# A change to a kernel

A Trainium2 kernel in Tile. Each change is traced through the code before it is run; then its result is given, and at the end why.

## The inputs

From the reference program:

~~~python
D_MODEL = 1024
BATCH = 1
SEQ = 256
DEPTH = 2
MIX_WIDTH = 2 * D_MODEL
HEAD_DIM = 128
HGRN_WIDTH = MIX_WIDTH // 2
NSA_WIDTH = MIX_WIDTH - HGRN_WIDTH
HGRN_HEADS = HGRN_WIDTH // HEAD_DIM
NSA_HEADS = NSA_WIDTH // HEAD_DIM
NSA_KV_GROUPS = 2
NSA_HEADS_PER_GROUP = NSA_HEADS // NSA_KV_GROUPS
KV_WIDTH = NSA_KV_GROUPS * HEAD_DIM
N_BRANCHES = 3
HGRN_CHUNK = 64
CMP_BLOCK = 32
CMP_STRIDE = 16
SEL_BLOCK = 64
N_SELECT = 16
WINDOW = 512
Q_BLOCK = 128
ROPE_THETA = 500000.0
ROT_DIM = HEAD_DIM // 4
NORM_EPS = 1e-6
FORCE_SCORE = 1e4
IN_SPLITS = (HGRN_WIDTH, HGRN_WIDTH, HGRN_WIDTH, HGRN_WIDTH,
             NSA_WIDTH, KV_WIDTH, KV_WIDTH, KV_WIDTH, KV_WIDTH, KV_WIDTH, KV_WIDTH,
             NSA_HEADS * N_BRANCHES, NSA_WIDTH)
IN_COLS = sum(IN_SPLITS)
kernel_name = "hgrn2_nsa_parallel_hybrid"
_drawn_inputs = setup_inputs
def setup_inputs(seed: int = 0) -> dict:
    key = jax.random.key(seed)
    k = jax.random.split(key, 16)
    def nrm(kk, shape, scale):
        return jax.random.normal(kk, shape, jnp.float32) * scale
    L, D = CMP_BLOCK, HEAD_DIM
    return {
        "x": nrm(k[0], (BATCH, SEQ, D_MODEL), 1.0),
        "pre_norm": 1.0 + nrm(k[1], (DEPTH, D_MODEL), 0.02),
        "post_norm": 1.0 + nrm(k[2], (DEPTH, D_MODEL), 0.02),
        "w_in": nrm(k[3], (DEPTH, D_MODEL, IN_COLS), D_MODEL ** -0.5),
        "hgrn_lb_logits": nrm(k[4], (DEPTH, HGRN_WIDTH), 0.5),
        "hgrn_out_norm": 1.0 + nrm(k[5], (DEPTH, HEAD_DIM), 0.02),
        "cmp_pos_k": nrm(k[6], (DEPTH, L, D), 0.1),
        "cmp_w1_k": nrm(k[7], (DEPTH, L * D, D), (L * D) ** -0.5),
        "cmp_b1_k": nrm(k[8], (DEPTH, D), 0.01),
        "cmp_w2_k": nrm(k[9], (DEPTH, D, D), D ** -0.5),
        "cmp_pos_v": nrm(k[10], (DEPTH, L, D), 0.1),
        "cmp_w1_v": nrm(k[11], (DEPTH, L * D, D), (L * D) ** -0.5),
        "cmp_b1_v": nrm(k[12], (DEPTH, D), 0.01),
        "cmp_w2_v": nrm(k[13], (DEPTH, D, D), D ** -0.5),
        "w_out": nrm(k[14], (DEPTH, MIX_WIDTH, D_MODEL), MIX_WIDTH ** -0.5),
    }
def setup_inputs(seed=0):
    import zlib
    import numpy as np
    out = dict(_drawn_inputs(seed))
    spreads = {}
    factors = {'cmp_pos_k': 8.0, 'cmp_b1_k': 64.0, 'cmp_b1_v': 8.0}
    for name, (base, spread) in spreads.items():
        noise = np.random.default_rng([zlib.crc32(name.encode()), seed]).standard_normal(out[name].shape)
        drawn = base * np.exp(spread * noise) if base else spread * noise
        out[name] = __import__('jax').numpy.asarray(drawn.astype(out[name].dtype))
    for name, factor in factors.items():
        out[name] = (out[name] * factor).astype(out[name].dtype)
    return out
~~~

## The kernel

This version passes the check below. Parts that the changes do not touch are left out, as marked.

~~~python
import heapq
import numpy as np
from contextlib import ExitStack
import concourse.bass as bass
import concourse.tile as tile
import concourse.bacc as bacc
from concourse import mybir
from concourse.bass_utils import run_bass_kernel_spmd
F32 = mybir.dt.float32
F32R = mybir.dt.float32r
U8 = mybir.dt.uint8
BF = mybir.dt.bfloat16
AF = mybir.ActivationFunctionType
OP = mybir.AluOpType
AX = mybir.AxisListType
D = 1024
T = 256
DEPTH = 2
HD = 128
NH = 8
G = 2
KT = D // 128
NT = T // 128
NCMP = 15
RH = 16
EPS = 1e-6
NEG = -1e30
C_HQ, C_HF, C_HI, C_HZ, C_NQ = 0, 1024, 2048, 3072, 4096
C_KC, C_KS, C_KW, C_NG, C_NZ = 5120, 5632, 6144, 6656, 6680
SCALE = HD ** -0.5
LEVELS = (1, 2, 4, 8, 16, 32)
CTW = 544
SAFE = 1e-35
UW = 1072
RING = 8
LAG = 6.0
CS = (0.0, 3.0)
CP = (2.0, 3.0)
# ... lines 39 to 41 left out
LQ = 4.0
LK = 8.0
LH = 10.0
PW = 7.0
PS = 48.0
def shape_tables():
    def rope(pos, scale):
        inv = np.float32(500000.0) ** (np.float32(-2.0) * np.arange(RH, dtype=np.float32) / np.float32(32))
        ang = pos.astype(np.float32)[:, None] * inv.astype(np.float32)[None, :]
        c = np.cos(ang.astype(np.float64)).astype(np.float32)
        s = np.sin(ang.astype(np.float64)).astype(np.float32)
        return np.concatenate([c, c, -s, s], axis=1) * np.float32(scale)
    t = np.arange(T)
    j = np.arange(128)
    parts = [np.eye(128, dtype=np.float32)]
    for scale in (SCALE, 1.0):
        r = rope(t, scale)
        parts.append(r[:128])
        parts.append(r[128:])
    e = 16 * np.arange(NCMP) + 31
    rc = np.zeros((128, 64), np.float32)
    rc[:NCMP] = rope(e, 1.0)
    parts.append(rc)
    for a in range(NT):
        cm = np.where(e[None, :] <= (a * 128 + j)[:, None], 0.0, NEG)
        parts.append(np.concatenate([cm, np.full((128, 1), NEG / 10)], axis=1).astype(np.float32))
    sel = np.zeros((128, 2, 30), np.float32)
    for part in range(2):
        for a in range(2):
# ... lines 71 to 73 left out
            sel[34 * part + 32 + a, a, :] = 1.0
    parts.append(sel.reshape(128, 60))
    f = np.concatenate(parts, axis=1).astype(np.float32)
    f = np.ascontiguousarray(np.pad(f, ((0, 0), (0, CTW - f.shape[1]))))
    causal = np.where(j[None, :] <= j[:, None], 0.0, NEG).astype(np.float32)
# ... lines 79 to 81 left out
    for b in LEVELS:
        tt = np.concatenate([np.arange(x + b, x + 2 * b) for x in range(0, 128, 2 * b)])
        ms.append((j[:, None] // (2 * b) == tt[None, :] // (2 * b)) & (j[:, None] % (2 * b) < b))
    m = np.ascontiguousarray(np.concatenate(ms, axis=1).astype(np.float32))
    return f, f2, m
def build(ctx, tc, A, out):
    nc = tc.nc
    V, S, P = nc.vector, nc.scalar, nc.tensor
    cp = ctx.enter_context(tc.tile_pool(name="cp", bufs=1))
    wp = ctx.enter_context(tc.tile_pool(name="wp", bufs=1))
    sp = ctx.enter_context(tc.tile_pool(name="sp", bufs=2))
    pp = ctx.enter_context(tc.tile_pool(name="pp", bufs=1, space=bass.MemoryType.PSUM))
    def bank(tag, bufs):
        return pp.tile([128, 512], F32, name="ps_" + tag, tag=tag, bufs=bufs)
    def mmb():
        return bank("mm", 3)
    def sb_():
        return bank("s", 2)
    def tb():
        return bank("t", 2)
    def ob():
        return bank("o", 1)
    clock, heap, count = [0.0], [], [0]
    def later(lag, fn, ch):
        heapq.heappush(heap, (clock[0] + lag, count[0], ch, fn))
        count[0] += 1
    def tick(us):
        clock[0] += us
        while heap and heap[0][0] <= clock[0]:
            heapq.heappop(heap)[3]()
    def flush(*chs):
        while any(h[2] in chs for h in heap):
            due = min(h for h in heap if h[2] in chs)
            heap.remove(due)
            heapq.heapify(heap)
            due[3]()
    def quad(a, g, dt):
        return wp.tile([128, 4, 128], dt, name="q%d%d" % (a, g), tag="q%d%d" % (a, g), bufs=1)
    def slot(tag, dt=F32):
        return wp.tile([128, 1088 if tag in ("N0", "N1") else 1024], dt, name="s" + tag, tag=tag, bufs=1)
    def small(shape, nm, bufs=2):
        return sp.tile(shape, F32, name=nm, tag=nm, bufs=bufs)
    dp = ctx.enter_context(tc.tile_pool(name="dp", bufs=1, space=bass.MemoryType.DRAM))
    xs = dp.tile([T, D], F32, name="xs")
    def load_x(l, tiles=range(NT), parts=1):
        src = A["x"][0] if l == 0 else xs
        r = []
        n = D // parts
        for a in tiles:
            t = slot("B%d" % (2 + a))[:, :D]
            for q in range(parts):
                nc.sync.dma_start(out=t[:, q * n:(q + 1) * n], in_=src[a * 128:(a + 1) * 128, q * n:(q + 1) * n])
            r.append(t)
        return r
    def load_bc(tag, src, l):
        g = slot(tag)[:, :D]
        nc.sync.dma_start(out=g, in_=src[l:l + 1, :].to_broadcast([128, D]))
        return [g[:, 0:512], g[:, 512:1024]]
    def in_group(l, c0, n):
        w = A["w_in"][l].rearrange("(k p) n -> p k n", p=128)
        return [(w[:, 2 * u:2 * u + 2, c0:c0 + n], (2, n)) for u in range(KT // 2)]
    def in_pairs(l, c0):
        w = A["w_in"][l].rearrange("(k p) n -> p k n", p=128)
        return [(w[:, 4 * u:4 * u + 4, c0 + 256 * h:c0 + 256 * h + 256], (4, 256)) for h in range(2) for u in range(2)]
    def cmp_units(l, nm):
        w = A[nm][l].rearrange("(a r d) o -> d r a o", a=2, r=16)
        return [(w[:, 4 * u:4 * u + 4], (4, 2, 128)) for u in range(4)]
    def out_units(l):
        w = A["w_out"][l].rearrange("(k p) n -> p k n", p=128)
        return [(w[:, k, :], (D,)) for k in range(2 * KT)]
    plan = []
    for l in range(DEPTH):
        plan += in_group(l, C_NQ, 512) + in_group(l, C_NQ + 512, 512)
        plan += in_pairs(l, C_HF) + in_pairs(l, C_HF + 512)
# ... lines 156 to 162 left out
    class Ring:
        def __init__(self):
            self.made, self.taken, self.used = [], 0, 0
            self.split, self.lag = [], 0.0
        def convert(self, n):
            while len(self.split) < n:
                raw, hi, lo, shaped = self.made[len(self.split)]
                S.copy(out=hi, in_=raw)
                V.tensor_tensor(out=lo, in0=raw, in1=hi.bitcast(F32), op=OP.subtract)
                self.split.append((shaped(hi), shaped(lo)))
        def fill(self, n=RING):
            while len(self.made) < min(len(plan), self.used + n):
# ... lines 175 to 177 left out
                raw = wp.tile([128, UW], F32, name="raw", tag="raw", bufs=3)[:, :w]
                hi = wp.tile([128, UW], F32R, name="whi", tag="whi", bufs=RING)[:, :w]
                lo = wp.tile([128, UW], F32R, name="wlo", tag="wlo", bufs=RING)[:, :w]
                def shaped(t, dims=dims):
                    if len(dims) == 3:
                        return t.rearrange("p (a b c) -> p a b c", a=dims[0], b=dims[1])
                    if len(dims) == 2:
                        return t.rearrange("p (a b) -> p a b", a=dims[0])
                    return t
                if len(dims) == 3:
                    for a in range(dims[1]):
                        nc.sync.dma_start(out=shaped(raw)[:, :, a, :], in_=src[:, :, a, :])
                else:
                    nc.sync.dma_start(out=shaped(raw), in_=src)
                self.made.append((raw, hi, lo, shaped))
                if self.lag:
                    later(self.lag, lambda n=len(self.made): self.convert(n), "w")
                else:
                    self.convert(len(self.made))
        def take(self, n):
            self.convert(self.taken + n)
            r = self.split[self.taken:self.taken + n]
            assert len(r) == n
            self.taken += n
            return r
        def done(self, n):
            self.used += n
            self.fill()
    ct = cp.tile([128, CTW], F32, name="ct")
# ... lines 207 to 212 left out
    cm3 = cp.tile([128, 384], BF, name="cm3")
    posh = cp.tile([128, 128], F32R, name="posh")
    posl = cp.tile([128, 128], F32R, name="posl")
    colT = cp.tile([128, 32], F32, name="colT")
    lb = cp.tile([128, 2, NH], F32, name="lb")
    w2 = cp.tile([128, 2, 128], F32, name="w2")
    eps_t = cp.tile([128, 1], F32, name="eps_t")
    eps_w = cp.tile([128, 1], F32, name="eps_w")
    pat = cp.tile([128, 1024], U8, name="pat")
    mask64 = cp.tile([128, 128], U8, name="mask64")
    fl = cp.tile([128, DEPTH * 2], F32, name="fl")
    act3 = cp.tile([128, G, 96], F32, name="act3")
    pcs = cp.tile([128, 4, 96], F32, name="pcs")
    ATt = cp.tile([128, 2048], F32, name="ATt")
    AT = [ATt[:, 1024 * i:1024 * (i + 1)].rearrange("p (x t) -> p x t", x=8) for i in range(2)]
    kTh = cp.tile([128, G, 528], F32R, name="kTh")
    kTl = cp.tile([128, G, 528], F32R, name="kTl")
    def consts():
        nc.sync.dma_start(out=ct, in_=A["ct"])
    def consts2():
        rows = sp.tile([128, 128], F32, name="rows", tag="st", bufs=2)
        prow = sp.tile([128, 128], F32, name="prow", tag="st", bufs=2)
        m2 = sp.tile([128, 256], F32, name="m2", tag="st", bufs=2)
# ... lines 236 to 253 left out
        V.tensor_copy(out=posh, in_=ps[:, 0:128])
        V.tensor_tensor(out=posl, in0=ps[:, 0:128], in1=posh.bitcast(F32), op=OP.subtract)
        V.tensor_copy(out=colT, in_=ps[:, 128:160])
        V.tensor_copy(out=mask64, in_=m2[:, 128:256])
        V.tensor_copy(out=cm3[:, 128:256], in_=m2[:, 0:128])
        lower_bound()
    def lower_bound():
# ... lines 261 to 264 left out
        V.tensor_tensor(out=m, in0=z0, in1=z1, op=OP.max)
        V.tensor_tensor(out=e[:, 0, :], in0=z0, in1=m, op=OP.subtract)
        V.tensor_tensor(out=e[:, 1, :], in0=z1, in1=m, op=OP.subtract)
        S.activation(out=e, in_=e, func=AF.Exp)
        V.tensor_tensor(out=s, in0=e[:, 0, :], in1=e[:, 1, :], op=OP.add)
        V.reciprocal(out=s, in_=s)
        V.tensor_tensor(out=e, in0=e, in1=s[:, None, :].to_broadcast([128, 2, NH]), op=OP.mult)
        V.tensor_tensor(out=s, in0=e[:, 0, :], in1=e[:, 1, :], op=OP.add)
        V.tensor_tensor(out=s, in0=s, in1=e[:, 0, :], op=OP.subtract)
        V.tensor_scalar(out=lb[:, 0, :], in0=s, scalar1=0.0, scalar2=None, op0=OP.max)
        V.tensor_scalar(out=lb[:, 1, :], in0=lb[:, 0, :], scalar1=-1.0, scalar2=1.0, op0=OP.mult, op1=OP.add)
    Hhi = cp.tile([128, NT, KT, 128], F32R, name="Hhi")
    Hlo = cp.tile([128, NT, KT, 128], F32R, name="Hlo")
    N = [None, None]
    qlo = cp.tile([128, NT, NH, 128], F32R, name="qlo")
    Qh, OT = {}, {}
    vhi = cp.tile([128, NT, 2, T], F32R, name="vhi")
    vlo = cp.tile([128, NT, 2, T], F32R, name="vlo")
    vcs = cp.tile([128, G, HD], F32R, name="vcs")
    gt = cp.tile([128, NT, NH, 3], F32, name="gt")
    def rstd_of(ss, n, width, nm):
        r = small([128, width], nm)
        S.activation(out=r, in_=ss, func=AF.Sqrt, bias=eps_t, scale=1.0 / n)
        V.reciprocal(out=r, in_=r)
        return r
    def norm_in(xa, a, gpre, tag, lag):
        h = slot(tag)[:, :D]
        ss = small([128, 2], "ss")
        for q in range(2):
            S.activation(out=h[:, q * 512:(q + 1) * 512], in_=xa[:, q * 512:(q + 1) * 512], func=AF.Square,
                         accum_out=ss[:, q:q + 1])
        V.tensor_tensor(out=ss[:, 0:1], in0=ss[:, 0:1], in1=ss[:, 1:2], op=OP.add)
        r = rstd_of(ss[:, 0:1], D, 1, "r1")
        for q in range(2):
            V.scalar_tensor_tensor(out=h[:, q * 512:(q + 1) * 512], in0=xa[:, q * 512:(q + 1) * 512], scalar=r,
                                   in1=gpre[q], op0=OP.mult, op1=OP.mult)
        def turn_h():
            for q in range(2):
                ps = tb()
                for k in range(4):
                    P.transpose(out=ps[:, k * 128:(k + 1) * 128],
                                in_=h[:, (4 * q + k) * 128:(4 * q + k + 1) * 128], identity=ident)
                hi = Hhi[:, a, 4 * q:4 * q + 4, :].rearrange("p k t -> p (k t)")
                lo = Hlo[:, a, 4 * q:4 * q + 4, :].rearrange("p k t -> p (k t)")
                S.copy(out=hi, in_=ps)
                V.tensor_tensor(out=lo, in0=ps, in1=hi.bitcast(F32), op=OP.subtract)
        if lag:
            later(lag, turn_h, "n")
        else:
            turn_h()
    def mm_a(ps, un, u, a, c, n):
        for i in range(2):
            k = 2 * u + i
            hh, hl = Hhi[:, a, k, :], Hlo[:, a, k, :]
            wh, wl = (t[:, i, c:c + n] for t in un)
            P.matmul(out=ps, lhsT=hh, rhs=wh, start=k == 0, stop=False)
            P.matmul(out=ps, lhsT=hh, rhs=wl, start=False, stop=False)
            P.matmul(out=ps, lhsT=hl, rhs=wh, start=False, stop=k == KT - 1)
        tick(6 * n / 2400.0)
    def mm_b(ps, un, u, c):
        for i in range(4):
            k = 4 * u + i
            hh, hl = Hhi[:, :, k, :], Hlo[:, :, k, :]
            wh, wl = (t[:, i, c:c + 128] for t in un)
            P.matmul(out=ps, lhsT=wh, rhs=hh, start=k == 0, stop=False)
            P.matmul(out=ps, lhsT=wh, rhs=hl, start=False, stop=False)
            P.matmul(out=ps, lhsT=wl, rhs=hh, start=False, stop=k == KT - 1)
            if i % 2:
                tick(6 * 256 / 2400.0)
    def rope(dst, src, tab, n, scale, rows=128):
        t = small([128, n, 32], "rt%d" % n)[:rows]
        S.activation(out=dst[:, :, 32:], in_=src[:, :, 32:], func=AF.Copy, scale=scale)
        c = tab[:rows, None, 0:32].to_broadcast([rows, n, 32])
        s0 = tab[:rows, None, 32:48].to_broadcast([rows, n, 16])
        s1 = tab[:rows, None, 48:64].to_broadcast([rows, n, 16])
        V.tensor_tensor(out=t, in0=src[:, :, 0:32], in1=c, op=OP.mult)
        V.tensor_tensor(out=dst[:, :, 0:16], in0=src[:, :, 16:32], in1=s0, op=OP.mult)
        V.tensor_tensor(out=dst[:, :, 16:32], in0=src[:, :, 0:16], in1=s1, op=OP.mult)
        V.tensor_tensor(out=dst[:, :, 0:32], in0=dst[:, :, 0:32], in1=t, op=OP.add)
    def a_pair(ring, evac, lag):
        units, ps = [], {}
        for n in range(8 + lag):
            for a, i in ((0, n), (1, n - lag)):
                if not 0 <= i < 8:
                    continue
                if a == 0:
# ... lines 351 to 359 left out
    def b_group(ring, evac):
        for hp in range(2):
            un = ring.take(2)
            ps = mmb()
            for i in range(2):
                for u in range(2):
                    mm_b(ps[:, i * 256:(i + 1) * 256], un[u], u, i * 128)
                    if i:
                        ring.done(1)
            evac(hp, ps)
    def nq_evac(a, g, ps):
        st = sp.tile([128, 4, 128], F32, name="st", tag="st", bufs=2)
        rope(st, ps.rearrange("p (h d) -> p h d", h=4), rope_q[a], 4, SCALE)
        def turn_q():
            tp = tb()
            for h in range(4):
                P.transpose(out=tp[:, h * 128:(h + 1) * 128], in_=st[:, h, :], identity=ident)
            Qh[a, g] = quad(a, g, F32R)
            hi = Qh[a, g].rearrange("p h t -> p (h t)")
            lo = qlo[:, a, 4 * g:4 * g + 4, :].rearrange("p h t -> p (h t)")
            S.copy(out=hi, in_=tp)
            V.tensor_tensor(out=lo, in0=tp, in1=hi.bitcast(F32), op=OP.subtract)
        later(LQ, turn_q, "q")
    def nz(ring):
        for g in range(2):
            held = []
            def evac(hp, ps):
                held.append(ps)
                if hp == 0:
                    return
                flush("a%d" % g)
                for i in range(2):
                    z = small([128, 512], "st")
                    S.activation(out=z, in_=held[i], func=AF.Silu)
                    for a in range(NT):
                        ov = OT[a, g][:, 2 * i:2 * i + 2, :]
                        V.tensor_tensor(out=ov, in0=z.rearrange("p (h a t) -> p h a t", h=2, a=2)[:, :, a], in1=ov,
                                        op=OP.mult)
                if g:
                    S.activation(out=eps_w, in_=z[:, 0:1], func=AF.Sqrt, bias=eps_t, scale=0.0)
            b_group(ring, evac)
    def nsplit():
        for a in range(NT):
            for g in range(2):
                zv = OT[a, g]
                hi, lo = Hhi[:, a, 4 * g:4 * g + 4, :], Hlo[:, a, 4 * g:4 * g + 4, :]
                S.copy(out=hi, in_=zv)
                V.tensor_tensor(out=lo, in0=zv, in1=hi.bitcast(F32), op=OP.subtract)
    def kcvc(l, ring):
        kcs = []
        def evac(i, ps):
            KC = slot("N%d" % i, F32R).rearrange("p (r c) -> p r c", c=68)
            src = ps.rearrange("p (g m r) -> p g m r", g=2, r=16)
            hi = KC[:, :, 0:32].rearrange("p r (g m) -> p g m r", g=2)
            lo = KC[:, :, 34:66].rearrange("p r (g m) -> p g m r", g=2)
            for g in range(G):
                S.copy(out=hi[:, g], in_=src[:, g])
                V.tensor_tensor(out=lo[:, g], in0=src[:, g], in1=hi[:, g].bitcast(F32), op=OP.subtract)
            for c0, p_ in ((32, posh), (66, posl)):
                pv = p_[:, (2 * i + l) * 32:(2 * i + l + 1) * 32].rearrange("p (a r) -> p r a", a=2)
                V.tensor_copy(out=KC[:, :, c0:c0 + 2], in_=pv.bitcast(F32))
            kcs.append(KC)
        b_group(ring, evac)
        return kcs
    def compress(l, i, ring, KC):
        un = ring.take(4)
        yp = sb_()
        for r in range(16):
            wh, wl = (t[:, r % 4].rearrange("p a o -> p (a o)") for t in un[r // 4])
            P.matmul(out=yp[0:68, 0:256], lhsT=KC[:, r, :], rhs=wh, start=r == 0, stop=False)
            P.matmul(out=yp[0:68, 0:256], lhsT=KC[:, r, :], rhs=wl, start=False, stop=r == 15)
            if r % 4 == 3:
                ring.done(1)
# ... lines 433 to 435 left out
        S.copy(out=ys[0:68], in_=yp[0:68, 0:256])
        def sums():
            y1 = tb()
            for a in range(2):
                P.matmul(out=y1[:, 0:30], lhsT=ys[0:68, a * 128:(a + 1) * 128], rhs=sel[0:68, a, :],
                         start=a == 0, stop=a == 1)
            S.activation(out=act, in_=y1[:, 0:30], func=AF.Silu, bias=colT[:, 2 * i + l:2 * i + l + 1])
            if i:
                S.activation(out=eps_w, in_=act[:, 0:1], func=AF.Exp, scale=0.0)
                a3 = act3.rearrange("p g (c n) -> p g c n", c=3)
                S.copy(out=a3[:, :, :, 0:NCMP], in_=act.rearrange("p (g n) -> p g n", g=2)[:, :, None, :]
                       .to_broadcast([128, 2, 3, NCMP]))
            later(L2[i], second, "c")
        def second():
            y2 = tb()
            n = 96 if i else NCMP
            for g in range(G):
                lhs = act3[:, g, :] if i else act[:, g * 15:(g + 1) * 15]
                P.matmul(out=y2[0:n, g * 128:(g + 1) * 128], lhsT=lhs, rhs=w2[:, i, :], start=True, stop=True)
            y2v = y2[0:n, 0:256].rearrange("p (g d) -> p g d", g=2)
            if i:
# ... lines 457 to 459 left out
            kst = sp.tile([128, 2, 128], F32, name="kst", tag="st", bufs=2)
            rope(kst[0:NCMP], y2v, rope_c, 2, 1.0, NCMP)
            def third():
                tp = tb()
                for g in range(G):
                    P.transpose(out=tp[:, g * 128:g * 128 + NCMP], in_=kst[0:NCMP, g, :],
                                identity=ident[0:NCMP, 0:NCMP])
                split_k(256, NCMP, tp.rearrange("p (g n) -> p g n", g=4)[:, 0:2, 0:NCMP])
            later(L3, third, "c")
        later(L1[i], sums, "c")
    def split_k(o, n, src):
        S.copy(out=kTh[:, :, o:o + n], in_=src)
        V.tensor_tensor(out=kTl[:, :, o:o + n], in0=src, in1=kTh[:, :, o:o + n].bitcast(F32), op=OP.subtract)
    KOFF = ((128, 0), (272, 400))
    def keys(a, br, ps):
        kst = sp.tile([128, 2, 128], F32, name="kst", tag="st", bufs=2)
        rope(kst, ps.rearrange("p (g d) -> p g d", g=2), rope_k[a], 2, 1.0)
        def turn_k():
            tp = tb()
            for g in range(G):
                P.transpose(out=tp[:, g * 128:(g + 1) * 128], in_=kst[:, g, :], identity=ident)
            o = KOFF[br][a]
            split_k(o, 128, tp[:, 0:256].rearrange("p (g t) -> p g t", g=2))
        later(LK, turn_k, "k")
    def vals(a, br, ps):
        hi, lo = vhi[:, a, br, :], vlo[:, a, br, :]
        S.copy(out=hi, in_=ps)
        V.tensor_tensor(out=lo, in0=ps, in1=hi.bitcast(F32), op=OP.subtract)
    def kv_s(ring):
        un = ring.take(4)
        for a in range(NT):
            ps = mmb()
            for u in range(4):
                mm_a(ps, un[u], u, a, 0, 512)
                if a:
                    ring.done(1)
            keys(a, 0, ps[:, 0:256])
            vals(a, 0, ps[:, 256:512])
    def kv_w(ring):
        un = ring.take(4)
        for a in range(NT):
# ... lines 501 to 509 left out
            vals(a, 1, ps[:, 0:256])
            S.activation(out=gt[:, a].rearrange("p h b -> p (h b)"), in_=ps[:, 256:280], func=AF.Sigmoid)
    def attend(a, g):
        nk = a + 1
# ... lines 514 to 519 left out
        def scores(i):
            if i % per == 0:
                tag = (("N2",), ("N3", "B4"), ("B2",), ("B3", "B4"))[2 * g + a][i // per]
                box["P"] = slot(tag).rearrange("p (i b t) -> p i b t", i=per, b=2)
            Pm.append(box["P"][:, i % per])
            ps = sb_()
            qh, ql = Qh[a, g][:, i, :], qlo[:, a, 4 * g + i, :]
            def qk(out, k0, k1):
                P.matmul(out=out, lhsT=qh, rhs=kTh[:, g, k0:k1], start=True, stop=False)
                P.matmul(out=out, lhsT=qh, rhs=kTl[:, g, k0:k1], start=False, stop=False)
                P.matmul(out=out, lhsT=ql, rhs=kTh[:, g, k0:k1], start=False, stop=True)
            if a == 0:
                qk(ps[:, 0:272], 128, 400)
                sb = [ps[:, 0:128], ps[:, 144:272]]
                mk = [cm3[:, 128:256]] * 2
                cm = ps[:, 128:144]
            else:
                flush("k")
                qk(ps[:, 0:272], 0, 272)
# ... lines 539 to 542 left out
                cm = ps[:, 256:272]
            V.tensor_tensor(out=pc[:, i, :], in0=cm, in1=cmask[a], op=OP.add)
            for b in range(2):
                V.tensor_tensor_reduce(out=sb[b], in0=sb[b], in1=mk[b], scale=-1.0, scalar=3e38, op0=OP.add,
                                       op1=OP.min, accum_out=nm[:, i, b:b + 1])
            for b in range(2):
                S.activation(out=Pm[i][:, b, :], in_=sb[b], func=AF.Exp, bias=nm[:, i, b:b + 1], scale=-1.0,
                             accum_out=sm[:, i, 1 + b:2 + b])
        def cmp_exp():
            m = small([128, 4], "cm")
            V.tensor_reduce(out=m, in_=pc, axis=AX.X, op=OP.max)
            V.tensor_tensor(out=pc, in0=pc, in1=m[:, :, None].to_broadcast([128, 4, 16]), op=OP.subtract)
            S.activation(out=pc, in_=pc, func=AF.Exp)
        def coefs():
            V.tensor_reduce(out=sm[:, :, 0], in_=pc, axis=AX.X, op=OP.add)
            V.tensor_scalar(out=sm, in0=sm, scalar1=1e-30, scalar2=None, op0=OP.max)
            V.reciprocal(out=sm, in_=sm)
            V.tensor_tensor(out=sm, in0=sm, in1=gt[:, a, 4 * g:4 * g + 4, :], op=OP.mult)
            V.tensor_tensor(out=pc, in0=pc, in1=sm[:, :, 0:1].to_broadcast([128, 4, 16]), op=OP.mult)
# ... lines 562 to 569 left out
        def turn_c():
            box["pcT"] = sp.tile([128, 512], F32R, name="pcT", tag="st", bufs=2)
            tp = tb()
            for h in range(4):
                P.transpose(out=tp[0:96, h * 128:(h + 1) * 128], in_=pcs[:, h, :], identity=ident)
            S.copy(out=box["pcT"][0:96], in_=tp[0:96])
        def turn_p(turn, hp, k):
            PT = slot("%s%d" % ("NB"[g], turn % 2), F32R)[:, 0:1024].rearrange("p (x y) -> p x y", x=2)
            kp = nk - 1 - k
            tp = tb()
            for b in range(2):
                c = (kp if b == 0 else k) * 128
                for i in range(2):
                    P.transpose(out=tp[:, (b * 2 + i) * 128:(b * 2 + i + 1) * 128],
                                in_=Pm[2 * hp + i][:, b, c:c + 128], identity=ident)
            S.copy(out=PT[:, 0, :], in_=tp)
            V.tensor_tensor(out=PT[:, 1, :], in0=tp, in1=PT[:, 0, :].bitcast(F32), op=OP.subtract)
            PTs[hp, k] = PT
        def values(hp, k):
# ... lines 589 to 592 left out
            PT = PTs.pop((hp, k))
            if k == 0:
                P.matmul(out=oh, lhsT=vcs[0:96, g, :], rhs=box["pcT"][0:96, hp * 256:(hp + 1) * 256],
                         start=True, stop=False)
            for b in range(2):
                ph, pl = (PT[:, z, b * 256:(b + 1) * 256] for z in range(2))
                vh, vl = (t[:, k, b, g * 128:(g + 1) * 128] for t in (vhi, vlo))
                P.matmul(out=oh, lhsT=vh, rhs=ph, start=False, stop=False)
                P.matmul(out=oh, lhsT=vh, rhs=pl, start=False, stop=False)
                P.matmul(out=oh, lhsT=vl, rhs=ph, start=False, stop=(k == nk - 1 and b == 1))
            if (hp, k) == (1, nk - 1):
                OT[a, g] = quad(a, g, F32)
                S.copy(out=OT[a, g], in_=box["o"].rearrange("p (h t) -> p h t", h=4))
        soft = [lambda i=i: scores(i) for i in range(4)] + [cmp_exp, coefs]
        steps = [(hp, k) for hp in range(2) for k in range(nk)]
        late = [lambda: turn_p(0, *steps[0]), turn_c]
        for n, st in enumerate(steps):
            if n + 1 < len(steps):
                late.append(lambda m=n + 1: turn_p(m, *steps[m]))
            late.append(lambda m=n: values(*steps[m]))
        return soft, late
    def attention(wait, span):
# ... lines 615 to 617 left out
        for a, g in order + [(None, None)]:
            soft, late = attend(a, g) if a is not None else ([], [])
            ch = "a%d" % g if g is not None else None
            n = max(len(soft), len(prev))
            for i in range(n):
                if i < len(soft):
                    seq.append((1.0 if prev else 1.6, ch, soft[i]))
                if i < len(prev):
                    seq.append((1.0,) + prev[i])
            prev = [(ch, f) for f in late]
        step = span / sum(w for w, ch, f in seq)
# ... lines 629 to 631 left out
    HT = (("A0", "A1", "A2", "A3"), ("B0", "B1", "B2", "B3"))
    def hgrn_fk(l, c, ring, F, K, scaled):
        def evac(hp, ps):
            s = slice(hp * 512, hp * 512 + 512)
            S.activation(out=F[:, s], in_=ps, func=AF.Sigmoid)
            S.activation(out=K[:, s], in_=ps, func=AF.Sigmoid, scale=-1.0)
            if l > 0:
                for i in range(2):
                    h = 4 * c + 2 * hp + i
                    s1 = slice(hp * 512 + i * 256, hp * 512 + (i + 1) * 256)
                    S.activation(out=F[:, s1], in_=F[:, s1], func=AF.Identity, scale=lb[:, 1, h:h + 1],
                                 bias=lb[:, 0, h:h + 1])
                    if scaled:
                        V.tensor_scalar(out=K[:, s1], in0=K[:, s1], scalar1=lb[:, 1, h:h + 1], scalar2=None,
                                        op0=OP.mult)
        b_group(ring, evac)
    def hgrn_fast(l, c, ring):
        F, C, K, Q = (slot(t)[:, 0:1024] for t in HT[c])
        hgrn_fk(l, c, ring, F, K, False)
        fs = small([128, 8, 2, 2], "fs")
        ce = small([128, 8, 2, 2], "ce")
# ... lines 653 to 673 left out
        def forward():
            V.tensor_copy(out=fs.rearrange("p u x y -> p (u x y)"), in_=Fb[:, :, 0])
            V.memset(Fb[:, :, 0:1], 0.0)
            V.tensor_tensor_scan(out=C, data0=F, data1=pat, initial=0.0, op0=OP.mult, op1=OP.add)
        def ends():
            V.tensor_copy(out=ce.rearrange("p u x y -> p (u x y)"), in_=Cb[:, :, 31])
# ... lines 680 to 686 left out
            V.tensor_scalar(out=rc, in0=gc, scalar1=SAFE, scalar2=None, op0=OP.max)
            V.reciprocal(out=rc, in_=rc)
            okb = ok[:, :, None].to_broadcast([128, 8, 2])
            V.tensor_tensor(out=km[:, :, :, 1], in0=rc[:, 1], in1=okb, op=OP.mult)
# ... lines 691 to 697 left out
        def backward():
            V.tensor_tensor_scan(out=Q[:, 0:1023][:, ::-1], data0=F[:, 1:1024][:, ::-1],
                                 data1=K1[:, 1:1024][:, ::-1], initial=kf[:, 31:32], op0=OP.mult, op1=OP.add)
        def scale():
            V.tensor_tensor(out=K, in0=K, in1=Q, op=OP.mult)
        def refs():
            V.tensor_copy(out=base[:, :, :, 0], in_=fs[:, :, :, 0])
            V.tensor_tensor(out=base[:, :, :, 1], in0=fs[:, :, :, 0], in1=gc[:, 0], op=OP.mult)
            V.tensor_tensor(out=p64, in0=base[:, :, :, 1], in1=ce[:, :, :, 1], op=OP.mult)
            V.tensor_copy(out=mx[:, :, 0, :], in_=b4[:, :, 1, 0, :])
            V.tensor_tensor(out=mx[:, :, 1, :], in0=b4[:, :, 1, 1, :],
                            in1=p4[:, :, 1, 0:1].to_broadcast([128, 4, 2]), op=OP.mult)
            V.tensor_tensor(out=kx[:, :, 0], in0=c4[:, :, 0, 0, 1], in1=p4[:, :, 0, 1], op=OP.mult)
            V.tensor_copy(out=kx[:, :, 1], in_=c4[:, :, 0, 1, 1])
        def lower_keys():
            K4 = K.rearrange("p (h a x t) -> p h a x t", h=4, a=2, x=2)
            V.tensor_tensor(out=k64.rearrange("p (u t) -> p u t", u=8),
                            in0=K.rearrange("p (u x t) -> p u x t", u=8, x=2)[:, :, 0, :],
                            in1=ce[:, :, 0, 1:2].to_broadcast([128, 8, 64]), op=OP.mult)
            V.tensor_tensor(out=kxt.rearrange("p (h x t) -> p h x t", h=4, x=2), in0=K4[:, :, 0],
                            in1=kx[:, :, :, None].to_broadcast([128, 4, 2, 64]), op=OP.mult)
        for i, f in enumerate((forward, ends, backward, scale, refs, lower_keys)):
            later(CS[c] + CP[c] * i, f, "p%d" % c)
        def rest():
            flush("p%d" % c)
            def q_evac(hp, ps):
                s = slice(hp * 512, hp * 512 + 512)
                V.tensor_tensor(out=Q[:, s], in0=ps, in1=C[:, s], op=OP.mult)
# ... lines 726 to 728 left out
            V.tensor_tensor(out=q64.rearrange("p (u y t) -> p u y t", u=8, y=2),
                            in0=Q.rearrange("p (u x y t) -> p u x y t", u=8, x=2, y=2)[:, :, 1],
                            in1=base[:, :, 1, :, None].to_broadcast([128, 8, 2, 32]), op=OP.mult)
            V.tensor_tensor(out=qx.rearrange("p (h b t) -> p h b t", h=4, b=4),
                            in0=Q5[:, :, 1].rearrange("p h x y t -> p h (x y) t"),
                            in1=mx.rearrange("p h x y -> p h (x y)")[:, :, :, None].to_broadcast([128, 4, 4, 32]),
                            op=OP.mult)
            V.tensor_tensor(out=Qh[:, :, 0, :], in0=Qh[:, :, 0, :], in1=rf[:, :, None].to_broadcast([128, 16, 32]),
                            op=OP.mult)
            def block(hp):
                ps = sb_()
                for i in range(4):
                    b = 4 * hp + i
                    P.matmul(out=ps[:, i * 128:(i + 1) * 128], lhsT=K[:, b * 128:(b + 1) * 128],
                             rhs=Q[:, b * 128:(b + 1) * 128], start=True, stop=True)
                V.copy_predicated(out=AT[c][:, 4 * hp:4 * hp + 4, :],
                                  mask=mask64[:, None, :].to_broadcast([128, 4, 128]),
                                  data=ps.rearrange("p (i t) -> p i t", i=4))
            def level64():
                ps = sb_()
                for b in range(8):
                    P.matmul(out=ps[0:64, b * 64:(b + 1) * 64], lhsT=k64[:, b * 64:(b + 1) * 64],
                             rhs=q64[:, b * 64:(b + 1) * 64], start=True, stop=True)
                S.copy(out=AT[c][0:64, :, 64:128], in_=ps[0:64].rearrange("p (u t) -> p u t", u=8))
            for i, f in enumerate((lambda: block(0), lambda: block(1), level64, lambda: cross(kxt, qx, 128, c))):
                later(LH + 1.5 * i, f, "h%d" % c)
        return rest
    AXs = [None]
    def cross(kt, qt, st, c):
        ps = sb_()
        for i in range(4):
            P.matmul(out=ps[:, i * 128:(i + 1) * 128], lhsT=kt[:, i * st:i * st + 128],
                     rhs=qt[:, i * st:i * st + 128], start=True, stop=True)
        if c == 0:
            AXs[0] = slot("A3")
        S.copy(out=AXs[0][:, c * 512:(c + 1) * 512], in_=ps)
    def hgrn_general(l, c, ring, lm):
        Pf, qd, KS, QP = (slot(t)[:, 0:1024] for t in HT[c])
        hgrn_fk(l, c, ring, Pf, KS, True)
        def rest():
            def q_evac(hp, ps):
                s = slice(hp * 512, hp * 512 + 512)
                S.copy(out=qd[:, s], in_=ps)
                V.tensor_tensor(out=QP[:, s], in0=ps, in1=Pf[:, s], op=OP.mult)
            b_group(ring, q_evac)
            for hp in range(2):
                ps = sb_()
                for i in range(4):
                    b = 4 * hp + i
                    P.matmul(out=ps[:, i * 128:(i + 1) * 128], lhsT=KS[:, b * 128:(b + 1) * 128],
                             rhs=qd[:, b * 128:(b + 1) * 128], start=True, stop=True)
                V.tensor_tensor(out=AT[c][:, 4 * hp:4 * hp + 4, :], in0=ps.rearrange("p (i t) -> p i t", i=4),
                                in1=ident[:, None, :].to_broadcast([128, 4, 128]), op=OP.mult)
            for li, B in enumerate(LEVELS + (64,)):
                ps = sb_()
                nb = 64 // B
                qv = QP.rearrange("p (x two b) -> p x two b", two=2, b=B)
                kv_ = KS.rearrange("p (x two b) -> p x two b", two=2, b=B)
                pv = Pf.rearrange("p (x two b) -> p x two b", two=2, b=B)[:, :, :, 0:1]
                ms = 64 if B == 64 else 128
                for b in range(8):
                    P.matmul(out=ps[0:ms, b * 64:(b + 1) * 64].rearrange("p (x b) -> p x b", b=B),
                             lhsT=KS[:, b * 128:b * 128 + ms], rhs=qv[:, b * nb:(b + 1) * nb, 1, :],
                             start=True, stop=True)
                av = AT[c].rearrange("p x (n two b) -> p x n two b", two=2, b=B)[:, :, :, 1, :]
                pv4 = ps.rearrange("p (x n b) -> p x n b", x=8, b=B)
                if B == 64:
                    V.tensor_copy(out=av[0:64], in_=pv4[0:64])
                else:
                    mk = lm[:, li * 64:(li + 1) * 64].rearrange("p (n b) -> p n b", b=B)
                    V.copy_predicated(out=av, mask=mk[:, None].to_broadcast([128, 8, nb, B]), data=pv4)
                n = 1024 // (2 * B)
                V.tensor_tensor(out=qv[:, :, 1, :], in0=qv[:, :, 1, :], in1=pv[:, :, 0, :].to_broadcast([128, n, B]),
                                op=OP.mult)
                V.tensor_tensor(out=kv_[:, :, 0, :], in0=kv_[:, :, 0, :], in1=pv[:, :, 1, :].to_broadcast([128, n, B]),
                                op=OP.mult)
                if B < 64:
                    V.tensor_tensor(out=pv[:, :, 0, :], in0=pv[:, :, 0, :], in1=pv[:, :, 1, :], op=OP.mult)
            cross(KS, QP[:, 128:], 256, c)
        return rest
    def hgrn_o(l, vi):
        ax = AXs[0].rearrange("p (c i t) -> p c i t", c=2, i=4)
        ss = small([128, NT, 8], "hss")
        sq = slot("A2")
        def mix(a, c):
            o = sb_()
            for i in range(4):
                os_ = o[:, i * 128:(i + 1) * 128]
                h = 4 * c + i
                vs = slice(h * 128, (h + 1) * 128)
                if a:
                    P.matmul(out=os_, lhsT=ax[:, c, i, :], rhs=vi[0][:, vs], start=True, stop=False)
                P.matmul(out=os_, lhsT=AT[c][:, 2 * i + a, :], rhs=vi[a][:, vs], start=a == 0, stop=True)
            ov = AT[c].rearrange("p (i x) t -> p i x t", x=2)[:, :, a, :]
            S.copy(out=ov, in_=o.rearrange("p (i t) -> p i t", i=4))
            for i in range(4):
                S.activation(out=sq[:, i * 128:(i + 1) * 128], in_=ov[:, i, :], func=AF.Square,
                             accum_out=ss[:, a, 4 * c + i:4 * c + i + 1])
        def norm():
            r = small([128, NT, 8], "hr")
            S.activation(out=r, in_=ss, func=AF.Sqrt, bias=eps_t, scale=1.0 / HD)
            V.reciprocal(out=r, in_=r)
            rs[0] = r
        rs = [None]
        for n, (a, c) in enumerate(((0, 0), (0, 1), (1, 0), (1, 1))):
            later(3.0 + 1.5 * n, lambda a=a, c=c: mix(a, c), "o")
        later(9.5, norm, "o")
        return rs
    def hi(ring):
        flush("h0", "h1")
        vi = [slot("A0"), slot("A1")]
        def evac(a, g, ps):
            S.copy(out=vi[a][:, g * 512:(g + 1) * 512], in_=ps)
        a_pair(ring, evac, 3)
        return vi
    def hz(l, ring, rs):
        held = {}
        def evac(a, c, ps):
            held[a, c] = ps
            if c == 0:
                return
            flush("o", "a0")
            N[a] = [slot("N%d" % (2 * a + i), F32R)[:, 0:1024].rearrange("p (k t) -> p k t", k=NH) for i in range(2)]
            zg = slot("A2")
            for c in range(2):
                S.activation(out=zg[:, c * 512:(c + 1) * 512], in_=held[a, c], func=AF.Silu)
            for c in range(2):
                og = sp.tile([128, 4, 128], F32, name="og", tag="st", bufs=2)
                for i in range(4):
                    V.scalar_tensor_tensor(out=og[:, i, :], in0=AT[c][:, 2 * i + a, :],
                                           scalar=rs[0][:, a, 4 * c + i:4 * c + i + 1],
                                           in1=zg[:, (4 * c + i) * 128:(4 * c + i + 1) * 128],
                                           op0=OP.mult, op1=OP.mult)
                later(2.5 + 1.5 * c, lambda c=c, og=og: turn_o(a, c, og), "u")
        def turn_o(a, c, og):
            tp = tb()
            for i in range(4):
                P.transpose(out=tp[:, i * 128:(i + 1) * 128], in_=og[:, i, :], identity=ident)
            hi_, lo_ = (t[:, 4 * c:4 * c + 4, :].rearrange("p k t -> p (k t)") for t in N[a])
            gn = colT[:, 4 + l:5 + l]
            S.activation(out=hi_, in_=tp, func=AF.Copy, scale=gn)
            V.scalar_tensor_tensor(out=lo_, in0=tp, scalar=gn, in1=hi_.bitcast(F32), op0=OP.mult, op1=OP.subtract)
        a_pair(ring, evac, 8)
    def mm_o(ps, hi, lo, un, c, first, last):
        c0, n = c
        wh, wl = (t[:, c0:c0 + n] for t in un)
        P.matmul(out=ps, lhsT=hi, rhs=wh, start=first, stop=False)
        P.matmul(out=ps, lhsT=hi, rhs=wl, start=False, stop=False)
        P.matmul(out=ps, lhsT=lo, rhs=wh, start=False, stop=last)
        tick(3 * n / 2400.0)
    HALF = ((0, 512), (512, 512))
    LAST = ((0, 512), (512, 256), (768, 256))
    def finish(l, a, y, xa, gpost, gpre, parts):
        last = l == DEPTH - 1
        yn = slot("A%d" % (2 * a))[:, :D]
        sq = small([128, 512], "st")
        ss = small([128, 3], "yss")
        n = len(parts)
        for i, (c0, w) in enumerate(parts):
            S.activation(out=sq[:, 0:w], in_=y[i], func=AF.Square, accum_out=ss[:, i:i + 1])
            if i == 1:
                V.tensor_tensor(out=ss[:, 0:1], in0=ss[:, 0:1], in1=ss[:, 1:2], op=OP.add)
            V.tensor_tensor(out=yn[:, c0:c0 + w], in0=y[i], in1=gpost[:, c0:c0 + w], op=OP.mult)
        if n == 3:
            V.tensor_tensor(out=ss[:, 0:1], in0=ss[:, 0:1], in1=ss[:, 2:3], op=OP.add)
        r = rstd_of(ss[:, 0:1], D, 1, "r1")
        for c0, w in parts:
            s = slice(c0, c0 + w)
            V.scalar_tensor_tensor(out=xa[:, s], in0=yn[:, s], scalar=r, in1=xa[:, s], op0=OP.mult, op1=OP.add)
            dst = out[0] if last else xs
            nc.sync.dma_start(out=dst[a * 128:(a + 1) * 128, s], in_=xa[:, s])
        if not last:
            norm_in(xa, a, gpre, "A%d" % (2 * a + 1), 8.0 if a == 0 else 0)
    def out_proj(l, ring):
        xr = load_x(l)
        gpost = slot("B1")[:, :D]
        nc.sync.dma_start(out=gpost, in_=A["post_norm"][l:l + 1, :].to_broadcast([128, D]))
        gpre = load_bc("B0", A["pre_norm"], l + 1) if l + 1 < DEPTH else None
        y = [[mmb(), mmb()], [mmb(), ob()]]
        parts = [HALF, HALF]
        if l == DEPTH - 1:
            parts[1] = LAST
            tail = sb_()
            y[1] = [y[1][0], y[1][1][:, 0:256], tail[:, 0:256]]
        for k in range(8):
            un = ring.take(1)[0]
            for a in range(NT):
                for c, p in enumerate(parts[a]):
                    mm_o(y[a][c], N[a][0][:, k, :], N[a][1][:, k, :], un, p, k == 0, False)
            ring.done(1)
        un = ring.take(8)
        for a in range(NT):
            if a == 0 or l == DEPTH - 1:
                order = [(k, c) for c in range(len(parts[a])) for k in range(8)]
            else:
                order = [(k, c) for k in range(8) for c in range(2)]
            for k, c in order:
                mm_o(y[a][c], Hhi[:, a, k, :], Hlo[:, a, k, :], un[k], parts[a][c], False, k == 7)
                if a == 1 and c == len(parts[a]) - 1:
                    ring.done(1)
            finish(l, a, y[a], xr[a], gpost, gpre, parts[a])
    def layers(general):
        ring = Ring()
        lm = None
        if not general:
            V.memset(eps_t, EPS)
            S.activation(out=eps_w, in_=eps_t, func=AF.Sqrt)
        grow = slot("B0")[0:1, :D]
        ones = slot("B4")[0:1, 0:128]
        V.memset(ones, 1.0)
        nc.sync.dma_start(out=grow, in_=A["pre_norm"][0:1, :])
        xr = load_x(0, (0,), 2)
        gpre = [mmb(), mmb()]
        for q in range(2):
            P.matmul(out=gpre[q], lhsT=ones, rhs=grow[:, q * 512:(q + 1) * 512], start=True, stop=True)
        if general:
            lf = slot("B1")[:, 0:384]
            lm = pat[:, 0:384]
            nc.sync.dma_start(out=lf, in_=A["lm"])
            V.tensor_copy(out=lm, in_=lf)
        else:
            consts()
        ring.fill(2)
        norm_in(xr[0], 0, gpre, "A1", 0)
        xr += load_x(0, (1,), 1)
        ring.fill(4)
        norm_in(xr[1], 1, gpre, "A3", 0)
        ring.fill()
        ring.lag = LAG
        if not general:
            consts2()
        for l in range(DEPTH):
            a_pair(ring, nq_evac, 8 if l else 4)
            rests = []
            for c in range(2):
                if general:
                    rests.append(hgrn_general(l, c, ring, lm))
                else:
                    if l and c == 0:
                        nc.gpsimd.memset(ATt, 0.0)
                    rests.append(hgrn_fast(l, c, ring))
            for i, nm in enumerate(("cmp_w2_k", "cmp_w2_v")):
                nc.sync.dma_start(out=w2[:, i, :], in_=A[nm][l])
            kcs = kcvc(l, ring)
            kv_w(ring)
            compress(l, 0, ring, kcs[0])
            kv_s(ring)
            compress(l, 1, ring, kcs[1])
            flush("q")
            attention(PW, PS)
            for c in range(2):
                rests[c]()
            vi = hi(ring)
            rs = hgrn_o(l, vi)
            hz(l, ring, rs)
            nz(ring)
            flush("a0", "a1", "o", "u")
            if l == DEPTH - 1 and not general:
                decide()
            nsplit()
            out_proj(l, ring)
            flush("n")
    fi = cp.tile([1, 1], mybir.dt.int32, name="fi")
    def decide():
        fm = small([128, 1], "fm", 1)
        f1 = small([1, 1], "f1", 1)
        V.tensor_reduce(out=fm, in_=fl, axis=AX.X, op=OP.min)
        ps = tb()
        P.transpose(out=ps[0:1, 0:128], in_=fm, identity=ident)
        V.tensor_reduce(out=f1, in_=ps[0:1, 0:128], axis=AX.X, op=OP.min)
        V.tensor_scalar(out=fi, in0=f1, scalar1=SAFE, scalar2=None, op0=OP.is_lt)
    layers(False)
    v = nc.values_load(fi[0:1, 0:1], min_val=0, max_val=1,
                       skip_runtime_bounds_check_because="a comparison gives 0 or 1")
    with tc.If(v > 0, preferred_fallthrough_block=False):
        layers(True)
_INS = ["x", "pre_norm", "post_norm", "w_in", "hgrn_lb_logits", "hgrn_out_norm", "cmp_pos_k", "cmp_w1_k", "cmp_b1_k",
        "cmp_w2_k", "cmp_pos_v", "cmp_w1_v", "cmp_b1_v", "cmp_w2_v", "w_out"]
def kernel(**inputs):
    nc = bacc.Bacc("TRN2", target_bir_lowering=False, num_devices=1)
    arrays = {n: np.ascontiguousarray(inputs[n]) for n in _INS}
    arrays["ct"], arrays["ct2"], arrays["lm"] = shape_tables()
    A = {n: nc.dram_tensor("in_" + n, a.shape, mybir.dt.from_np(a.dtype), kind="ExternalInput").ap()
         for n, a in arrays.items()}
    out = nc.dram_tensor("out_x", (1, T, D), F32, kind="ExternalOutput").ap()
    with tile.TileContext(nc) as tc, ExitStack() as ctx:
        build(ctx, tc, A, out)
    r = run_bass_kernel_spmd(nc, [{"in_" + n: a for n, a in arrays.items()}], core_ids=[0])
    return r.results[0]["out_x"]
~~~

## The check

Each version is built for the chip and then run in the instruction-level simulator with its race detector on. The run must end, and the outputs must be finite and agree with the reference within bounds. A version can fail by a data race, a semaphore race, a deadlock, NaN or inf, wrong values, a read of memory that it has not written, or a refusal by the build. The simulator fills memory that was never written with NaN and refuses most reads of bytes that still belong to an earlier tile. Tile gives a tile its slot at its first write; tiles of one tag take their slots in the order in which the code first writes them, while other ready work may be reordered; a deadlock over slots is found when the kernel is built.

## Change 1, to the kernel above

~~~diff
--- before.py
+++ after.py
@@ -886,12 +886,13 @@
         n = len(parts)
         for i, (c0, w) in enumerate(parts):
             S.activation(out=sq[:, 0:w], in_=y[i], func=AF.Square, accum_out=ss[:, i:i + 1])
-            if i == 1:
-                V.tensor_tensor(out=ss[:, 0:1], in0=ss[:, 0:1], in1=ss[:, 1:2], op=OP.add)
+            if i:
+                V.tensor_tensor(out=ss[:, 0:1], in0=ss[:, 0:1], in1=ss[:, i:i + 1], op=OP.add)
+            if i == n - 1:
+                r = small([128, 1], "r1")
+                S.activation(out=r, in_=ss[:, 0:1], func=AF.Sqrt, bias=eps_t, scale=1.0 / D)
             V.tensor_tensor(out=yn[:, c0:c0 + w], in0=y[i], in1=gpost[:, c0:c0 + w], op=OP.mult)
-        if n == 3:
-            V.tensor_tensor(out=ss[:, 0:1], in0=ss[:, 0:1], in1=ss[:, 2:3], op=OP.add)
-        r = rstd_of(ss[:, 0:1], D, 1, "r1")
+        V.reciprocal(out=r, in_=r)
         for c0, w in parts:
             s = slice(c0, c0 + w)
             V.scalar_tensor_tensor(out=xa[:, s], in0=yn[:, s], scalar=r, in1=xa[:, s], op0=OP.mult, op1=OP.add)
@@ -899,7 +900,7 @@
             nc.sync.dma_start(out=dst[a * 128:(a + 1) * 128, s], in_=xa[:, s])
         if not last:
             norm_in(xa, a, gpre, "A%d" % (2 * a + 1), 8.0 if a == 0 else 0)
-    def out_proj(l, ring):
+    def out_proj(l, ring, before_last=None):
         xr = load_x(l)
         gpost = slot("B1")[:, :D]
         nc.sync.dma_start(out=gpost, in_=A["post_norm"][l:l + 1, :].to_broadcast([128, D]))
@@ -926,6 +927,8 @@
                 mm_o(y[a][c], Hhi[:, a, k, :], Hlo[:, a, k, :], un[k], parts[a][c], False, k == 7)
                 if a == 1 and c == len(parts[a]) - 1:
                     ring.done(1)
+            if a == 1 and before_last:
+                before_last()
             finish(l, a, y[a], xr[a], gpost, gpre, parts[a])
     def layers(general):
         ring = Ring()
@@ -986,7 +989,7 @@
             if l == DEPTH - 1 and not general:
                 decide()
             nsplit()
-            out_proj(l, ring)
+            out_proj(l, ring, read_flag if l == DEPTH - 1 and not general else None)
             flush("n")
     fi = cp.tile([1, 1], mybir.dt.int32, name="fi")
     def decide():
@@ -997,10 +1000,12 @@
         P.transpose(out=ps[0:1, 0:128], in_=fm, identity=ident)
         V.tensor_reduce(out=f1, in_=ps[0:1, 0:128], axis=AX.X, op=OP.min)
         V.tensor_scalar(out=fi, in0=f1, scalar1=SAFE, scalar2=None, op0=OP.is_lt)
+    flag = []
+    def read_flag():
+        flag.append(nc.values_load(fi[0:1, 0:1], min_val=0, max_val=1,
+                                   skip_runtime_bounds_check_because="a comparison gives 0 or 1"))
     layers(False)
-    v = nc.values_load(fi[0:1, 0:1], min_val=0, max_val=1,
-                       skip_runtime_bounds_check_because="a comparison gives 0 or 1")
-    with tc.If(v > 0, preferred_fallthrough_block=False):
+    with tc.If(flag[0] > 0, preferred_fallthrough_block=True):
         layers(True)
 _INS = ["x", "pre_norm", "post_norm", "w_in", "hgrn_lb_logits", "hgrn_out_norm", "cmp_pos_k", "cmp_w1_k", "cmp_b1_k",
         "cmp_w2_k", "cmp_pos_v", "cmp_w1_v", "cmp_b1_v", "cmp_w2_v", "w_out"]
~~~

### Trace

1. The diff, hunk by hunk.
- Hunk 1, `finish`: the two adds into `ss[:, 0:1]` become one add per trip with `i > 0`. The `Sqrt` of `rstd_of` moves into the last trip, writing a new `small([128, 1], "r1")`. `V.reciprocal` follows the loop. Touches tags `yss` and `r1` (bufs 2), `eps_t`, the PSUM tiles `y[i]`, and `yn` (tags A0, A2).
- Hunk 2: `out_proj` gains the argument `before_last`.
- Hunk 3: `before_last()` is called for `a == 1`, between the last `mm_o` and `finish`.
- Hunk 4: `read_flag` is passed only when `l == DEPTH - 1 and not general`.
- Hunk 5: `nc.values_load(fi[0:1, 0:1], ...)` moves into `read_flag` and is stored in the list `flag`. The `If` tests `flag[0] > 0`, and `preferred_fallthrough_block` goes from False to True.

2. Sums of squares with `parts = HALF`, n = 2 (layer 0 both tiles, layer 1 tile 0). Does `ss[:, 0]` hold the whole row before the `Sqrt`?
- i = 0: `accum_out=ss[:, 0:1]` covers columns 0..511, no add.
- i = 1: `accum_out=ss[:, 1:2]` covers columns 512..1023, then `ss0 = ss0 + ss[:, 1:2]`. Here `i == n - 1`, so `Sqrt` reads `ss[:, 0:1]` after the add in trace order.
- Column 2 of the `[128, 3]` tile is never written on this path. The highest index read is `i:i + 1` = 1:2, so the unwritten column stays unread.

3. Sums with `parts = LAST`, n = 3 (layer 1, a = 1).
- i = 0: ss0 covers columns 0..511.
- i = 1: ss1 covers 512..767 and ss0 += ss1. Since n − 1 = 2, no `Sqrt` is issued.
- i = 2: ss2 covers 768..1023, ss0 += ss2, then `Sqrt`.
- The result is (ss0 + ss1) + ss2, the same order of additions as before, with 512 + 256 + 256 = 1024 = D.

4. The inlined `rstd_of`. The old call expanded to `small([128, 1], "r1")`, then `Sqrt` with `bias=eps_t, scale=1.0 / n` for n = D, then the reciprocal in place. The new lines use `scale=1.0 / D`, not the local `n = len(parts)`, so the divisor is 1024 and not 2 or 3. The name `r` is bound on trip n − 1 for both values of n. It is written by `Sqrt`, rewritten by `V.reciprocal`, and first used as `scalar=r` after that. All operands are fp32 SBUF columns.

5. Neighbours on each engine for the moved `Sqrt`.
- ScalarE: Square(0), Square(1), [Square(2)], Sqrt, then the Squares of `norm_in`. This sequence is unchanged.
- VectorE traced order for n = 3 is now mult0, add1, mult1, add2, mult2, reciprocal. Before, add2 followed mult2.
- add2 needs Square(2), which needs the matmuls into `y[2]` and the earlier Squares that wrote `sq`. `Sqrt` needs add2, and the reciprocal needs `Sqrt`. mult2 needs `y[2]`, `gpost` and at most Square(2). No edge points backwards, so no cycle forms.
- `Sqrt` touches no PSUM. The pair that shares a bank is Square(i) on ScalarE and mult(i) on VectorE, both reading `y[i]`. The Trainium skill, "PSUM — Partial Sum Buffer", states that two engines reading one bank and quadrant at once collide. Tile serializes same-bank pairs of two engines within a tensor, and Square(i) is still traced before mult(i) in every trip.
- No wait is removed: the deleted lines reappear as tracked instructions on the same tiles.

6. Slots of tag `r1`, bufs 2. Can the earlier allocation block?
- Order of first writes in layer 0: finish(a=0), its `norm_in`, finish(a=1), its `norm_in`. In layer 1: finish(0), finish(1).
- This order is unchanged, because the allocation moves only past one `tensor_tensor` that writes `yn`.
- finish(0,1) takes the slot of finish(0,0), whose readers are the `scalar_tensor_tensor` lines on `xa` traced earlier. finish(1,1) takes the slot of the last `norm_in` of layer 0, already consumed.
- Neither release depends on mult(n − 1). Space is unchanged, since tag and shape are the same.

7. The moved read of `fi`. Who writes it first? In `layers(False)` at l = 1 the order is `decide()`, `nsplit()`, `out_proj(l, ring, read_flag)`. `decide` ends with `V.tensor_scalar(out=fi, in0=f1, ...)`, which writes the one int32 element. The load is therefore traced after its only writer. Nothing writes `fi` later, because `decide` is guarded by `not general`. The load waits on a VectorE instruction whose inputs (`fl`, a transpose into `tb()`) are all traced before `out_proj`, so that wait depends on nothing in `finish`. The writers of `fl` lie in lines left out and are untouched by the diff.

8. Python-level names. `flag` and `read_flag` are defined before `layers(False)` is called, so the closure resolves. `before_last` fires once, at l = 1, a = 1, and `flag[0]` exists at the `If`. In `layers(True)` the argument is None and `a == 1 and before_last` is false, so no load is traced inside the block.

9. The loaded value's lifetime. It now lives in a register from before finish(1,1) until the `If`. The instructions between are that `finish` (no `norm_in`, as `last` is true) and `flush("n")`, which is empty at l = 1 because `later(lag, turn_h, "n")` comes only from a lagged `norm_in`. All use static access patterns, and no printed line writes a register there. How `values_load` is scheduled in mid-block, the Trainium skill does not say. The printed lines give it one dependence, closed in step 7.

10. The `If`. The comparison is the same `> 0` on the same int32 element, so the branch decision depends on the same data. By its name, `preferred_fallthrough_block=True` selects which block falls through. The Trainium skill does not say more about it, and the printed condition is unaltered.
- Branch not taken: `out` holds the DMAs of finish(1,0) and finish(1,1).
- Branch taken: `layers(True)` rewrites `out`. Tile schedules an `If` block as a discrete unit that does not interleave with outside instructions, and the body's writes of `out` conflict with those of the fast path's tail, so its ordering against that tail does not rest on where the load sat.
- In the general path the changed `finish` behaves as in steps 2 to 6, with `eps_t` set by `V.memset(eps_t, EPS)` in the fast path.

11. Weighing. The arithmetic of `finish` is the same in value and order. Slot order, banks and space are unchanged, and no printed line produces a fault. The riskiest new access is the earlier `values_load` of `fi`, closed by `V.tensor_scalar(out=fi, ...)` in `decide()`, traced before `out_proj`. The remaining doubt is the builder's handling of a mid-block load and the flipped fallthrough option, which no printed line shows to fail. The forecast is a pass.

Verdict before the run: it passes the check (chance of passing: 88 in 100).

### Result

The version passed the check.

## Why change 1 passed

A near version deadlocked:

~~~text
DeadlockException: Deadlock detected!
Tile sB1_6143 (needed by I-6144, InstDMACopy from kernel.py::950) is waiting for a slot of tag 'B1' of pool 'wp' (bufs=1); all of that tag's slots are held by sB1_5808.
Tile sB3_6182 (needed by I-6183, InstDMACopy from kernel.py::133) is waiting for a slot of tag 'B3' of pool 'wp' (bufs=1); all of that tag's slots are held by sB3_5806.
Tile ps_mm_6244 (needed by I-6245, InstMatmult from kernel.py::320) is waiting for a slot of tag 'mm' of pool 'pp' (bufs=3); all of that tag's slots are held by ps_mm_5812, ps_mm_6139, ps_mm_6140.
[cut]
~~~

From that version to this one:

~~~diff
--- before.py
+++ after.py
@@ -901,5 +901,5 @@
         if not last:
             norm_in(xa, a, gpre, "A%d" % (2 * a + 1), 8.0 if a == 0 else 0)
-    def out_proj(l, ring):
+    def out_proj(l, ring, before_last=None):
         xr = load_x(l)
         gpost = slot("B1")[:, :D]
@@ -928,6 +928,6 @@
                 if a == 1 and c == len(parts[a]) - 1:
                     ring.done(1)
-            if a == 1 and l == DEPTH - 1:
-                return lambda: finish(l, a, y[a], xr[a], gpost, gpre, parts[a])
+            if a == 1 and before_last:
+                before_last()
             finish(l, a, y[a], xr[a], gpost, gpre, parts[a])
     def layers(general):
@@ -990,7 +990,6 @@
                 decide()
             nsplit()
-            last = out_proj(l, ring)
+            out_proj(l, ring, read_flag if l == DEPTH - 1 and not general else None)
             flush("n")
-        return last
     fi = cp.tile([1, 1], mybir.dt.int32, name="fi")
     def decide():
@@ -1002,11 +1001,11 @@
         V.tensor_reduce(out=f1, in_=ps[0:1, 0:128], axis=AX.X, op=OP.min)
         V.tensor_scalar(out=fi, in0=f1, scalar1=SAFE, scalar2=None, op0=OP.is_lt)
-    last = layers(False)
-    v = nc.values_load(fi[0:1, 0:1], min_val=0, max_val=1,
-                       skip_runtime_bounds_check_because="a comparison gives 0 or 1")
-    with tc.If(v > 0, preferred_fallthrough_block=True) as cond:
-        layers(True)()
-    with cond.Else():
-        last()
+    flag = []
+    def read_flag():
+        flag.append(nc.values_load(fi[0:1, 0:1], min_val=0, max_val=1,
+                                   skip_runtime_bounds_check_because="a comparison gives 0 or 1"))
+    layers(False)
+    with tc.If(flag[0] > 0, preferred_fallthrough_block=True):
+        layers(True)
 _INS = ["x", "pre_norm", "post_norm", "w_in", "hgrn_lb_logits", "hgrn_out_norm", "cmp_pos_k", "cmp_w1_k", "cmp_b1_k",
         "cmp_w2_k", "cmp_pos_v", "cmp_w1_v", "cmp_b1_v", "cmp_w2_v", "w_out"]
~~~

The weakest place was the join between the fast path's tail and the `If`. The line that keeps it right is `finish(l, a, y[a], xr[a], gpost, gpre, parts[a])`, traced inside `layers(False)` for the last tile too. Only `read_flag` moved ahead, and it reads `fi` after `decide()` wrote it. Every reader of `gpost` (tag B1), `xr[1]` (tag B3) and `y[1][0]` (tag mm) therefore stands before the block, and those slots can be released.

The near version returned that `finish` as a lambda and ran `last()` under `cond.Else()`, traced after the `If` body. The rule comes from the code and the message: a slot is freed only after its tile's last reader, and B1 and B3 have `bufs=1`. The body's DMA into `lf = slot("B1")` waits on `sB1_5808`, likely `gpost`. Its `load_x(0, (1,), 1)` needs B3, held by `sB3_5806`, likely `xr[1]`. For mm with three slots, `ps_mm_5812` is likely `y[1][0]`, and `ps_mm_6139` and `ps_mm_6140` are likely the body's two `gpre = [mmb(), mmb()]`, so the third request `ps_mm_6244` finds none free. The last readers of `sB1_5808`, `sB3_5806` and `ps_mm_5812` lay behind the block that needed the slots; the two `gpre` banks are last read inside the body, by `norm_in(xr[1], 1, gpre, "A3", 0)`, which itself waits for the load into B3.

The inlined `Sqrt` keeps `scale=1.0 / D` and the same order of adds. The chip was not run.

The trace in hindsight. Step 7 decided the forecast: `fi` is written in `decide()` before `out_proj`, with no later writer. Steps 2 to 4 closed the arithmetic (512 + 256 + 256 = 1024). The trace did not test the release of B1, B3 and mm before the `If`; step 10 treated ordering only, and step 6 only tag `r1`. Step 7 left the writers of `fl` to left-out lines, and step 10 read `preferred_fallthrough_block` from its name. The result settles, for build and simulator, that the mid-block `values_load` and the flipped option are accepted. Whether the branch was taken is not shown.

To carry over. When code moves across or around a `tc.If`, list the tiles still live at the block's entry and check that their last readers are traced before it whenever the body allocates the same tags and those tags have no slot to spare. When a `values_load` moves earlier, check that the writer of its bytes is still traced first.
